# A change to a kernel

A Trainium2 kernel in Tile for eight cores. Each change is traced through the code before it is run; then its result is given, and at the end why.

## The inputs

From the reference program:

~~~python
D_MODEL = 1024
BATCH = 1
SEQ = 1024
DEPTH = 1
HEAD_DIM = 64
ROPE_THETA = 10000.0
NORM_EPS = 1e-6
NEG_INF = -1e30
BIG = 1e4
NSA_HEADS = 8
NSA_KV_HEADS = 2
NSA_GROUP = NSA_HEADS // NSA_KV_HEADS
CMP_BLOCK = 32
CMP_STRIDE = 16
CMP_HIDDEN = 256
SLC_BLOCK = 64
SLC_TOPN = 8
SLC_LOCAL = 2
WINDOW = 512
NSA_QCHUNK = 64
DSA_HEADS = 8
IDX_HEADS = 4
IDX_DIM = 64
DSA_TOPK_MAX = 256
DSA_QCHUNK = 128
D_FF = -(-8 * D_MODEL // (3 * 256)) * 256
IN_SPLIT = (
    NSA_HEADS * HEAD_DIM,
    NSA_KV_HEADS * HEAD_DIM,
    NSA_KV_HEADS * HEAD_DIM,
    NSA_KV_HEADS * HEAD_DIM,
    NSA_KV_HEADS * HEAD_DIM,
    NSA_KV_HEADS * HEAD_DIM,
    NSA_KV_HEADS * HEAD_DIM,
    3 * NSA_HEADS,
    DSA_HEADS * HEAD_DIM,
    HEAD_DIM,
    HEAD_DIM,
    IDX_HEADS * IDX_DIM,
    IDX_DIM,
    IDX_HEADS,
    2 * D_MODEL,
)
D_IN = sum(IN_SPLIT)
kernel_name = 'hybrid_nsa_dsa_gated_block'
_drawn_inputs = setup_float32
def setup_float32(seed: int = 0) -> dict:
    key = jax.random.key(0)
    ks = jax.random.split(key, 17)
    f32 = jnp.float32
    def w(k, shape, fan_in):
        return jax.random.normal(k, shape, f32) * fan_in ** -0.5
    def gain(k, shape):
        return 1.0 + 0.05 * jax.random.normal(k, shape, f32)
    return {
        'x': jax.random.normal(ks[0], (BATCH, SEQ, D_MODEL), f32),
        'norm_mix': gain(ks[1], (DEPTH, D_MODEL)),
        'w_in': w(ks[2], (DEPTH, D_MODEL, D_IN), D_MODEL),
        'cmp_pos_k': 0.1 * jax.random.normal(ks[3], (DEPTH, CMP_BLOCK, HEAD_DIM), f32),
        'cmp_w1_k': w(ks[4], (DEPTH, CMP_BLOCK * HEAD_DIM, CMP_HIDDEN), CMP_BLOCK * HEAD_DIM),
        'cmp_w2_k': w(ks[5], (DEPTH, CMP_HIDDEN, HEAD_DIM), CMP_HIDDEN),
        'cmp_pos_v': 0.1 * jax.random.normal(ks[6], (DEPTH, CMP_BLOCK, HEAD_DIM), f32),
        'cmp_w1_v': w(ks[7], (DEPTH, CMP_BLOCK * HEAD_DIM, CMP_HIDDEN), CMP_BLOCK * HEAD_DIM),
        'cmp_w2_v': w(ks[8], (DEPTH, CMP_HIDDEN, HEAD_DIM), CMP_HIDDEN),
        'w_branch_nsa': w(ks[9], (DEPTH, NSA_HEADS * HEAD_DIM, D_MODEL), NSA_HEADS * HEAD_DIM),
        'w_branch_dsa': w(ks[10], (DEPTH, DSA_HEADS * HEAD_DIM, D_MODEL), DSA_HEADS * HEAD_DIM),
        'w_out': w(ks[11], (DEPTH, D_MODEL, D_MODEL), D_MODEL),
        'norm_ffn': gain(ks[12], (DEPTH, D_MODEL)),
        'w_gate': w(ks[13], (DEPTH, D_MODEL, D_FF), D_MODEL),
        'w_up': w(ks[14], (DEPTH, D_MODEL, D_FF), D_MODEL),
        'w_down': w(ks[15], (DEPTH, D_FF, D_MODEL), D_FF),
        'norm_final': gain(ks[16], (D_MODEL,)),
    }
def setup_float32(seed=0):
    import zlib
    import numpy as np
    out = dict(_drawn_inputs(seed))
    spreads = {}
    factors = {'norm_mix': 3.323, 'cmp_pos_k': 8.0, 'cmp_pos_v': 3.856, 'norm_ffn': 3.703}
    for name, (base, spread) in spreads.items():
        noise = np.random.default_rng([zlib.crc32(name.encode()), seed]).standard_normal(out[name].shape)
        drawn = base * np.exp(spread * noise) if base else spread * noise
        out[name] = __import__('jax').numpy.asarray(drawn.astype(out[name].dtype))
    for name, factor in factors.items():
        out[name] = (out[name] * factor).astype(out[name].dtype)
    return out
def setup_inputs():
    return {k: jnp.asarray(v).astype(jnp.bfloat16) for k, v in setup_float32(0).items()}
~~~

## The kernel

This version passes the check below. Parts that the changes do not touch are left out, as marked.

~~~python
import ml_dtypes
import numpy as np
from concourse import bass, mybir
from concourse.libnrt import PhysicalAddress, get_dma_mask_from_physical
from concourse.replica_groups import logical_to_physical_core_id
F32 = mybir.dt.float32
F16 = mybir.dt.float16
BF = mybir.dt.bfloat16
U16 = mybir.dt.uint16
I32 = mybir.dt.int32
AF = mybir.ActivationFunctionType
OP = mybir.AluOpType
AX = mybir.AxisListType
NEG = -30000.0
S = 1024
TOPK = 256
def input_shard_spec():
    return {}
def _tables():
    half = 32
    inv = (10000.0 ** (-np.arange(half, dtype=np.float32) / half)).astype(np.float32)
    ang = np.arange(S, dtype=np.float32)[:, None] * inv[None, :]
# ... lines 23 to 35 left out
    add = np.where(~adm, -1e30, np.where(forced, 1e4, 0.0)).astype(np.float32)
    hmr = np.tile((np.arange(4)[None, :] == (np.arange(128) // 32)[:, None]).astype(np.float32), (8, 1))
    io8 = np.tile(np.arange(1, 9, dtype=np.float32)[None, :], (1024, 1))
# ... lines 39 to 54 left out
    for pp in range(128):
        e4[pp, pp // 32, :, pp % 32] = 1.0
    ident = np.eye(128, dtype=np.float16)
    par = np.zeros((128, 2, 64), np.float16)
    for pp in range(128):
        par[pp, pp % 2, pp // 2] = 1.0
    pick = np.zeros((128, 2, 2, 32), np.float16)
    for pp in range(128):
        h, i = pp // 32, pp % 32
        pick[pp, h % 2, h // 2, i] = 1.0
    c16 = np.concatenate([ident, e4.reshape(128, 512), par.reshape(128, 128), pick.reshape(128, 128)], axis=1)
    return cs, small.astype(np.float32), cneg, c16, kst.reshape(512, S), qst
def kernel(tc, ins, outs):
# ... lines 68 to 79 left out
    P_ = tc.tile_pool(name="persist", bufs=1)
    W_ = tc.tile_pool(name="wts", bufs=9)
    PS_ = tc.tile_pool(name="ps", bufs=1, space=bass.MemoryType.PSUM)
    AT = tc.tile_pool(name="att", bufs=1, side="right")
    with P_ as sb, W_ as wp, PS_ as ps:
        at = AT.__enter__()
        EP = tc.tile_pool(name="early", bufs=1)
# ... lines 87 to 90 left out
        def wload(view, shape, wp=wp, ahead=2):
            t = wp.tile([128, 4096], BF, name="w", tag="w")
            n = shape[0] * shape[1]
            v = t[:, 0:n].rearrange("p (k c) -> p k c", k=shape[0])
            hk = shape[0] // 2
            for a, b in ((0, hk), (hk, shape[0])) if n > 2048 else ((0, shape[0]),):
                d = sp.dma_start(out=v[:, a:b, :], in_=view[:, a:b, :])
                if len(wq) >= ahead:
                    tc.add_manual_dep(d.ins, wq[-ahead].ins.name, dep, reason="pace")
                wq.append(d)
            return v
        def big(name="big"):
            return ps.tile([128, 1024], F32, name=name, tag="big", bufs=2)
        def bank(name="st"):
            return ps.tile([128, 512], F32, name=name, tag="st", bufs=3)
        def trb(shape, dt=F16, name="tr"):
            return ps.tile(shape, dt, name=name, tag="st", bufs=3)
        def bc(ap, axis, shape):
            return ap.unsqueeze(axis).to_broadcast(shape)
        xk = tp.tile([128, 1024], BF, name="xk", tag="a1")
        xq = sb.tile([128, 1024], BF, name="xq")
        sp.dma_start(out=xk[:], in_=x[bass.ds(pid * 128, 128), :])
        gmix = tp.tile([128, 1024], BF, name="gmix", tag="a2")
# ... lines 114 to 116 left out
        c16 = sb.tile([128, 896], F16, name="c16")
        sp.dma_start(out=c16[:], in_=d_c16[:, :])
        csk = tp.tile([128, 96], F32, name="csk")
        small = sb.tile([128, 205], F32, name="small")
        cneg = at.tile([128, 1024], F16, name="cneg")
        r2 = at.tile([128, 8, 640], F16, name="r2")
        qall = at.tile([128, 6, 512], F16, name="qall")
        qtail = at.tile([128, 2, 256], F16, name="qtail")
        ident = c16[:, 0:128]
        E4 = c16[:, 128:640]
        par = c16[:, 640:768].rearrange("p (a b) -> p a b", a=2)
# ... lines 128 to 134 left out
        eps = sb.tile([128, 1], F32, name="eps")
        pool.memset(eps[:], 1e-6)
        warm0 = sb.tile([128, 1], F32, name="warm0")
        act.activation(out=warm0[:], in_=eps[:], func=AF.Sqrt)
        def wcols(a, b):
            return w_in.rearrange("(k p) c -> p k c", p=128)[:, :, a:b]
# ... lines 141 to 146 left out
        w2 = tp.tile([128, 2, 2, 64], BF, name="w2")
        post = tp.tile([128, 2, 16], BF, name="post")
# ... lines 149 to 159 left out
        for c in range(2):
            sp.dma_start(out=qtail[64:128, c, :], in_=d_qst[:, 512:768])
        wG = [wload(wcols(2268 + 512 * c, 2268 + 512 * (c + 1)), (8, 512)) for c in range(4)]
        wbr = [wload(ins[n][0].rearrange("(k p) c -> p k c", p=128), (4, 1024)) for n in ("w_branch_nsa", "w_branch_dsa")]
        wo_v = ins["w_out"][0].rearrange("(k p) c -> p k c", p=128)
        wo = [wload(wo_v[:, 4 * a:4 * a + 4, :], (4, 1024)) for a in range(2)]
        def rsqrt_(ss, tag, newton):
            y = tp.tile([128, 4], F32, name="rs_y", tag=tag + "y")
            act.activation(out=y[:, 0:1], in_=ss, func=AF.Sqrt, scale=1.0 / 1024, bias=eps[:, 0:1])
            dve.reciprocal(out=y[:, 1:2], in_=y[:, 0:1])
            if not newton:
                return y[:, 1:2]
            v = tp.tile([128, 1], F32, name="rs_v", tag=tag + "v")
            dve.tensor_scalar(out=v[:], in0=ss, scalar1=1.0 / 1024, scalar2=1e-6, op0=OP.mult, op1=OP.add)
            dve.scalar_tensor_tensor(out=y[:, 2:3], in0=y[:, 1:2], scalar=v[:, 0:1], in1=y[:, 1:2], op0=OP.mult, op1=OP.mult)
            dve.tensor_scalar(out=y[:, 2:3], in0=y[:, 2:3], scalar1=-0.5, scalar2=1.5, op0=OP.mult, op1=OP.add)
            dve.tensor_tensor(out=y[:, 3:4], in0=y[:, 2:3], in1=y[:, 1:2], op=OP.mult)
            return y[:, 3:4]
        def mm(out, terms, first=True, last=True):
            n = len(terms)
            for i, (l, r_) in enumerate(terms):
                pe.matmul(out, lhsT=l, rhs=r_, start=(first and i == 0), stop=(last and i == n - 1), skip_group_check=True)
        def rope(dst, z, cs, nh, eng=None, after=None):
            dve = eng or nc.vector
            t2 = tp.tile([128, 8, 64], F32, name="ropet", tag="xT1k" if eng else "ropet", bufs=1)
# ... lines 185 to 188 left out
            if after is not None:
                tc.add_manual_dep(i0.ins, after.ins.name, nosync, reason="order")
# ... lines 191 to 194 left out
        MS = tc.manual_schedule(engines={mybir.EngineType.PE, mybir.EngineType.Activation, mybir.EngineType.DVE})
        MS.__enter__()
        sums, gained, his, los = {}, {}, {}, {}
        T = {}
        def n_sum(tag, xsrc):
            junk = tp.tile([128, 1024], BF, name="junk", tag="junk")
            sums[tag] = tp.tile([128, 1], F32, name="ss", tag=tag + "ss")
            act.activation(out=junk[:], in_=xsrc, func=AF.Square, accum_out=sums[tag][:])
        def n_gain(tag, xsrc):
            gained[tag] = tp.tile([128, 1024], F32, name="xg", tag="rl", bufs=2)
            pool.tensor_tensor(out=gained[tag][:], in0=xsrc, in1=gmix[:], op=OP.mult)
        def n_hi(tag, r, xsrc):
            his[tag] = tp.tile([128, 1024], F16, name="hi", tag="xhi" + tag)
            dve.scalar_tensor_tensor(out=his[tag][:], in0=xsrc, scalar=r, in1=gmix[:], op0=OP.mult, op1=OP.mult)
        def n_lo(tag, r):
            los[tag] = tp.tile([128, 1024], F16, name="lo", tag="xlo" + tag)
            dve.scalar_tensor_tensor(out=los[tag][:], in0=gained[tag][:], scalar=r, in1=his[tag][:], op0=OP.mult, op1=OP.subtract)
        def n_T(src, a, tag, copy):
            pt = ps.tile([128, 8, 128], F16, name="xT", tag="st", bufs=3)
            for k in range(8):
                pe.transpose(out=pt[:, k, :], in_=src[:, 128 * k:128 * k + 128], identity=ident)
            d = (at if (a, tag) == (0, "q") else tp).tile([128, 8, 128], F16, name="xT%d%s" % (a, tag), tag="xT%d%s" % (a, tag))
            for k in (0, 4):
                copy(out=d[:, k:k + 4, :], in_=pt[:, k:k + 4, :])
            return d
        rk = tp.tile([128, 8, 64], F32, name="rk", tag="a3")
        sendi = tp.tile([128, 128], F16, name="sendi")
        send1 = tp.tile([128, 384], F16, name="send1")
        send2 = tp.tile([64, 5, 128], F16, name="send2")
        send3 = tp.tile([128, 5, 65], F16, name="send3")
        pool.memset(send3[:, :, 64:65], 1.0)
        ri = at.tile([128, 8, 128], F16, name="ri")
        r1 = tp.tile([128, 8, 384], F16, name="r1")
        r3 = at.tile([128, 8, 325], F16, name="r3")
        CC = tc.collective(replica_groups=[list(range(8))], shared_outs=[ri[:], r1[:], r2[0:64, :, :], r3[:]], sems=4)
# ... lines 230 to 242 left out
        zx = bank("zx")
        mm(zx[:, 0:64], [(kh[:, k, :], wI[:, k, 384:448]) for k in range(8)] + [(kl[:, k, :], wI[:, k, 384:448]) for k in range(8)])
        n_lo("q", rQ)
        qh = n_T(his["q"], 0, "q", act.copy)
        rope(rk[:, 0:1, :], zx[:, 0:64].rearrange("p (h d) -> p h d", d=64), csk[:], 1)
        ikp = tp.tile([128, 2, 64], F16, name="ikp")
        dve.tensor_copy(out=ikp[:, 0, :], in_=rk[:, 0, :])
        dve.tensor_tensor(out=ikp[:, 1, :], in0=rk[:, 0, :], in1=ikp[:, 0, :], op=OP.subtract)
        ql = n_T(los["q"], 1, "q", act.copy)
        ptk = trb([128, 128], name="ptk")
        pe.transpose(out=ptk[:], in_=ikp[:].rearrange("p a d -> p (a d)"), identity=ident)
        act.copy(out=sendi[:], in_=ptk[:])
        cc.remote_dma_broadcast_einops(ri[:], sendi[:], remote_sem=s0, repeat="R p f -> S p R f")
        zi = bank("zi")
        mm(zi[:, 0:256], [(qh[:, k, :], wI[:, k, 128:384]) for k in range(8)] + [(ql[:, k, :], wI[:, k, 128:384]) for k in range(8)])
        zg = trb([128, 32], F32, name="zg")
        mm(zg[:, 0:4], [(qh[:, k, :], wI[:, k, 448:452]) for k in range(8)] + [(ql[:, k, :], wI[:, k, 448:452]) for k in range(8)])
        zk = bank("zk")
        mm(zk[:, 0:256], [(kh[:, k, :], wK0[:, k, 0:256]) for k in range(8)], last=False)
        mm(zk[:, 0:128], [(kl[:, k, :], wK0[:, k, 0:128]) for k in range(8)], first=False)
        riq = tp.tile([128, 8, 64], F32, name="riq", tag="rq", bufs=2)
        rope(riq[:, 0:4, :], zi[:, 0:256].rearrange("p (h d) -> p h d", d=64), csq, 4)
        iq3 = tp.tile([128, 2, 4, 64], F16, name="iq3")
        dve.tensor_copy(out=iq3[:, 0, :, :], in_=riq[:, 0:4, :])
        dve.tensor_tensor(out=iq3[:, 1, :, :], in0=riq[:, 0:4, :], in1=iq3[:, 0, :, :], op=OP.subtract)
        iw = tp.tile([128, 4], F32, name="iw")
        dve.tensor_copy(out=iw[:], in_=zg[:, 0:4])
        iqT = tp.tile([128, 4, 128], F16, name="iqT")
        iqL = tp.tile([128, 4, 128], F16, name="iqL")
        for part, dst in ((0, iqT), (1, iqL)):
            pq = bank("pq")
            for h in range(4):
                for a in range(2):
                    pe.matmul(pq[64 * a:64 * a + 64, 128 * h:128 * h + 128], lhsT=iq3[:, part, h, :], rhs=ident, start=True, stop=True, skip_group_check=True)
            act.copy(out=dst[:].rearrange("p h t -> p (h t)"), in_=pq[:])
        z0 = zk[:, 0:256].rearrange("p (h d) -> p h d", d=64)
        kcp = tp.tile([128, 6, 64], F16, name="kcp")
        act.copy(out=kcp[:, 4:6, :], in_=z0[:, 2:4, :])
        zk2 = big("zk2")
        mm(zk2[:, 512:640], [(kh[:, k, :], wI[:, k, 0:128]) for k in range(8)])
        mm(zk2[:, 0:256], [(kh[:, k, :], wK0[:, k, 256:512]) for k in range(8)])
        rope(rk[:, 1:3, :], z0[:, 0:2, :], csk[:], 2)
        dve.tensor_copy(out=kcp[:, 0:2, :], in_=rk[:, 1:3, :])
        dve.tensor_tensor(out=kcp[:, 2:4, :], in0=rk[:, 1:3, :], in1=kcp[:, 0:2, :], op=OP.subtract)
        mm(zk2[:, 256:512], [(kh[:, k, :], wK1[:, k, 0:256]) for k in range(8)])
        ptc = trb([128, 6, 64], F32, name="ptc")
        for c in range(6):
            for a in range(2):
# ... lines 291 to 294 left out
        kz = tp.tile([128, 5, 64], F32, name="kz", tag="kz")
# ... lines 296 to 299 left out
        k16 = tp.tile([128, 5, 64], F16, name="k16")
# ... lines 301 to 303 left out
        score = at.tile([128, 1024], F32, name="score")
        def index_mm(h):
            pi = big("pi")
            for c in range(2):
                mm(pi[:, 512 * c:512 * c + 512], [(iqT[:, h, :], ikT[:, 4 * c:4 * c + 4, :]), (iqL[:, h, :], ikT[:, 4 * c:4 * c + 4, :])])
            rl = tp.tile([128, 1024], F32, name="rl", tag="rl", bufs=2)
            act.activation(out=rl[:], in_=pi[:], func=AF.Relu)
            if h == 0:
                dve.tensor_scalar(out=score[:], in0=rl[:], scalar1=iw[:, 0:1], scalar2=None, op0=OP.mult)
            else:
                dve.scalar_tensor_tensor(out=score[:], in0=rl[:], scalar=iw[:, h:h + 1], in1=score[:], op0=OP.mult, op1=OP.add)
# ... lines 315 to 319 left out
        index_mm(2)
        pkt = trb([64, 5, 128], name="pkt")
        for c in range(5):
            pe.transpose(out=pkt[:, c, :], in_=k16[:, c, :], identity=ident)
        act.copy(out=send2[:], in_=pkt[:])
        cc.remote_dma_broadcast_einops(r2[0:64, :, :], send2[:].rearrange("p c f -> p (c f)"), remote_sem=s2, repeat="R p f -> S p R f")
# ... lines 326 to 332 left out
        V = r3[:].rearrange("p r (c d) -> p r c d", c=5)
        ROUNDS = 12
        ra = at.tile([128, 1], F32, name="ra")
        sn = at.tile([128, 1024], F32, name="sn")
        s16 = at.tile([128, 1024], F16, name="s16")
        nb0 = at.tile([128, 1], F32, name="nb0")
        pool.memset(nb0[:], 0.0)
        pre0 = at.tile([128, 1], F32, name="pre0")
        pool.memset(pre0[:], -0.5)
        cnt0 = at.tile([128, 1], F32, name="cnt0")
        rs_ = {"u": nb0, "pre": pre0, "k": 0}
        def normalise_scores():
            dve.tensor_reduce(out=ra[:], in_=score[:], axis=AX.X, op=OP.max, apply_absolute_value=True)
            dve.tensor_scalar(out=ra[:], in0=ra[:], scalar1=1e-30, scalar2=None, op0=OP.max)
            dve.reciprocal(out=ra[:], in_=ra[:])
            dve.scalar_tensor_tensor(out=sn[:], in0=score[:], scalar=ra[:, 0:1], in1=cneg, op0=OP.mult, op1=OP.add)
        def rnd():
            k = rs_["k"]
            assert k < ROUNDS
            rs_["k"] = k + 1
            sj = at.tile([128, 1024], F16, name="sj", tag="sj")
            cnt = at.tile([128, 1], F32, name="cnt", tag="cnt", bufs=2) if k else cnt0
            act.activation(out=sj[:], in_=(s16 if k else sn)[:], func=AF.Sign, scale=2.0 ** max(k - 1, 0), bias=rs_["u"][:, 0:1], accum_out=cnt[:])
            u = at.tile([128, 1], F32, name="u", tag="u", bufs=2)
            pool.tensor_scalar(out=u[:], in0=cnt[:], scalar1=float(2 * TOPK - S), scalar2=rs_["pre"][:, 0:1], op0=OP.is_lt, op1=OP.add)
            pre = at.tile([128, 1], F32, name="pre", tag="pre", bufs=2)
            pool.tensor_scalar(out=pre[:], in0=u[:], scalar1=2.0, scalar2=-0.5, op0=OP.mult, op1=OP.add)
            rs_["u"], rs_["pre"] = u, pre
        zq_ = tp.tile([128, 1024], F16, name="zeq", tag="a1")
        zr = tp.tile([128, 1024], F16, name="zrank", tag="a2")
        n0 = at.tile([128, 1], F32, name="n0")
        def zeros_0():
            dve.tensor_scalar(out=zq_[:], in0=sn[:], scalar1=0.0, scalar2=None, op0=OP.is_equal)
        def zeros_a():
            dve.tensor_tensor_scan(out=zr[:], data0=zq_[:], data1=zq_[:], initial=1024.0, op0=OP.add, op1=OP.max)
        def zeros_w():
            dve.tensor_scalar(out=n0[:], in0=zr[:, 1023:1024], scalar1=cnt0[:, 0:1], scalar2=2.0, op0=OP.subtract, op1=OP.mult)
            dve.tensor_scalar(out=n0[:], in0=n0[:], scalar1=1024.0, scalar2=None, op0=OP.add)
            dve.scalar_tensor_tensor(out=zq_[:], in0=zr[:], scalar=-4.0, in1=zq_[:], op0=OP.mult, op1=OP.mult)
        def zeros_b():
            dve.scalar_tensor_tensor(out=sn[:], in0=zq_[:], scalar=n0[:, 0:1], in1=sn[:], op0=OP.add, op1=OP.min)
        KO = [0, 256, 768, 1536, 2560]
        KD = at.tile([128, 2560], F16, name="KD")
# ... lines 376 to 379 left out
        def topk():
            hi_ = at.tile([128, 1], F32, name="hi_")
            dve.tensor_scalar(out=hi_[:], in0=rs_["u"][:], scalar1=-2.0 ** (1 - ROUNDS), scalar2=2.0 ** -ROUNDS, op0=OP.mult, op1=OP.add)
            zk_ = at.tile([128, 1024], F16, name="zk_")
            need = at.tile([128, 1], F32, name="need")
            dve.tensor_scalar(out=zk_[:], in0=s16[:], scalar1=hi_[:, 0:1], scalar2=0.0, op0=OP.is_gt, op1=OP.add, accum_out=need[:])
            dve.scalar_tensor_tensor(out=score[:], in0=zk_[:], scalar=-8.0, in1=sn[:], op0=OP.mult, op1=OP.add)
            t8 = at.tile([128, 8], F32, name="t8")
# ... lines 388 to 391 left out
            o8 = at.tile([128, 8], F32, name="o8")
            th = at.tile([128, 1], F32, name="th")
# ... lines 394 to 399 left out
        qFh = tp.tile([64, 8, 128], F16, name="qFh")
        qFl = tp.tile([64, 8, 128], F16, name="qFl")
        qlo = tp.tile([128, 8, 64], F16, name="qlo")
        def q_mm(name, terms):
            zqs[name] = bank("zq" + name)
            mm(zqs[name][:], terms)
        def q_rope(name):
            rqs[name] = tp.tile([128, 8, 64], F32, name="rq", tag="rq", bufs=2)
            rope(rqs[name][:], zqs[name][:].rearrange("p (h d) -> p h d", d=64), csq, 8)
            q16s[name] = tp.tile([128, 8, 64], F16, name="q16", tag="q16", bufs=2)
            dve.tensor_copy(out=q16s[name][:], in_=rqs[name][:])
        def q_out_f32(name):
            hold["zs"] = zs = tp.tile([128, 8, 64], F32, name="zs", tag="xT0k")
            act.copy(out=zs[:].rearrange("p h d -> p (h d)"), in_=zqs[name][:])
        def q_rope_pool(name):
            rqs[name] = tp.tile([128, 8, 64], F32, name="rq", tag="rq", bufs=2)
            rope(rqs[name][:], hold["zs"][:], csq, 8, eng=pool)
            q16s[name] = tp.tile([128, 8, 64], F16, name="q16", tag="q16", bufs=2)
            pool.tensor_copy(out=q16s[name][:], in_=rqs[name][:])
        def q_all():
            for g in range(2):
                dve.tensor_copy(out=qall[0:64, g, :].rearrange("p (j h i) -> p h j i", j=4, h=4),
                                in_=qFh[:, 4 * g:4 * g + 4, :].rearrange("p h (j i) -> p h j i", j=4))
        def q_turn(src):
            pt = trb([64, 8, 128], name="pt")
            for h in range(8):
                pe.transpose(out=pt[:, h, :], in_=src[:, h, :], identity=ident)
            return pt
        def q_out(pt, c, g):
            act.copy(out=qall[0:64, c + g, :].rearrange("p (j h i) -> p h j i", j=4, h=4),
                     in_=pt[:, 4 * g:4 * g + 4, :].rearrange("p h (j i) -> p h j i", j=4))
        th_a = tp.tile([128, 24], F32, name="th_a")
        ga = tp.tile([128, 24], F16, name="ga")
        ga32 = tp.tile([128, 24], F32, name="ga32")
        gtmp = tp.tile([128, 24, 4], F32, name="gtmp")
        gsel = at.tile([128, 4, 3, 2], F32, name="gsel")
        zgs = []
        hold = {}
        def gate_0():
            zgs.append(trb([128, 24], F32, name="zga"))
            mm(zgs[0][:], [(qh[:, k, :], wK1[:, k, 256:280]) for k in range(8)])
        def gate_a():
            act.activation(out=th_a[:], in_=ga32[:], func=AF.Tanh, scale=0.5)
        def gate_a2():
            dve.tensor_scalar(out=ga[:], in0=th_a[:], scalar1=0.5, scalar2=0.5, op0=OP.mult, op1=OP.add)
        def gate_b():
            hold["pg"] = trb([128, 4, 24], F32, name="pg")
            for j in range(4):
                pe.matmul(hold["pg"][:, j, :], lhsT=E4[:, 128 * j:128 * j + 128], rhs=ga[:], start=True, stop=True, skip_group_check=True)
        def gate_out():
            dve.tensor_tensor(out=gtmp[:], in0=hold["pg"][:].rearrange("p j (a h) -> p (j a) h", h=4), in1=bc(hm, 1, [128, 24, 4]), op=OP.mult)
            dve.tensor_reduce(out=gsel[:].rearrange("p j b g -> p (j b g)"), in_=gtmp[:], axis=AX.X, op=OP.add)
        sg = sb.tile([128, 2048], F16, name="sg")
        pgms = {}
        def gm(c, half):
            if half == 0:
                pgms[c] = bank("pgm")
            mm(pgms[c][:], [(qh[:, k, :], wG[c][:, k, :]) for k in range(4 * half, 4 * half + 4)], first=half == 0, last=half == 1)
        def gm_out(c):
            act.activation(out=sg[:, 512 * c:512 * c + 512], in_=pgms[c][:], func=AF.Tanh, scale=0.5)
        phs, pbs, bias = {}, {}, {}
        gel = tp.tile([128, 4, 128], F32, name="gel", tag="a3")
        g16 = tp.tile([128, 4, 128], F16, name="g16")
        glo = tp.tile([128, 2, 128], F16, name="glo")
        def c_bias(a):
            pb = ps.tile([128, 4], F32, name="pb", tag="o", bufs=1)
            for hc in range(2):
                mm(pb[:, hc:hc + 1], [(w1[a][:, l, 128 * hc:128 * hc + 128], post[:, a, l:l + 1]) for l in range(16)])
            bias[a] = tp.tile([128, 2], F32, name="bias%d" % a)
            pbs[a] = pb
        def c_bias_out(a):
            dve.tensor_copy(out=bias[a][:], in_=pbs[a][:, 0:2])
        def c_mm(a, hc):
            if hc == 0:
                phs[a] = bank("ph")
            terms = [(l, c0) for l in range(16) for c0 in ((0, 2) if a == 0 else (4,))]
            for i, (l, c0) in enumerate(terms):
                o = phs[a][:, 256 * hc:256 * hc + 256].rearrange("p (g n) -> p g n", g=2)[:, :, (1 if l < 8 else 0):(65 if l < 8 else 64)]
                mv = r1[:].rearrange("p r (c m e) -> p c r m e", c=6, e=8)[:, c0:c0 + 2, :, :, l % 8]
                pe.matmul(o.rearrange("p g (r m) -> p g r m", r=8), lhsT=w1[a][:, l, 128 * hc:128 * hc + 128], rhs=mv,
                          start=(i == 0), stop=(i == len(terms) - 1), skip_group_check=True)
        def c_gelu(a):
            for hc in range(2):
                act.activation(out=gel[:, 2 * a + hc, 0:126].rearrange("p (g n) -> p g n", g=2),
                               in_=phs[a][:, 256 * hc:256 * hc + 256].rearrange("p (g n) -> p g n", g=2)[:, :, 1:64],
                               func=AF.Gelu_apprx_tanh, bias=bias[a][:, hc:hc + 1])
        def c_round(a):
            dve.tensor_copy(out=g16[:, 2 * a:2 * a + 2, 0:126], in_=gel[:, 2 * a:2 * a + 2, 0:126])
            if a == 0:
                dve.tensor_tensor(out=glo[:, :, 0:126], in0=gel[:, 0:2, 0:126], in1=g16[:, 0:2, 0:126], op=OP.subtract)
        kch = tp.tile([64, 2, 64], F16, name="kch")
        kcl = tp.tile([64, 2, 64], F16, name="kcl")
        pool.memset(kch[:], 0.0)
        pool.memset(kcl[:], 0.0)
        vcs = tp.tile([64, 2, 64], F16, name="vcs")
        def c_keys():
            hold["pkc"] = trb([64, 512], F32, name="pkc")
            mm(hold["pkc"][:, 0:126], [(w2[:, 0, hc, :], s_[:, hc, 0:126]) for hc in range(2) for s_ in (g16, glo)])
        def c_keys_out():
            pk_ = hold["pkc"][:, 0:126].rearrange("p (g n) -> p g n", g=2)
            dve.tensor_copy(out=kch[:, :, 0:63], in_=pk_)
            dve.tensor_tensor(out=kcl[:, :, 0:63], in0=pk_, in1=kch[:, :, 0:63], op=OP.subtract)
        def c_values():
            hold["pvc"] = trb([64, 128], F32, name="pvc")
            for g in range(2):
                mm(hold["pvc"][0:63, 64 * g:64 + 64 * g], [(g16[:, 2 + hc, 63 * g:63 * g + 63], w2[:, 1, hc, :]) for hc in range(2)])
        def c_values_out():
            act.copy(out=vcs[0:63, :, :], in_=hold["pvc"][0:63, :].rearrange("p (g d) -> p g d", g=2))
        sc = tp.tile([128, 8, 64], F32, name="sc", tag="xT0k")
        mxc = tp.tile([128, 8], F32, name="mxc")
        ec = tp.tile([128, 8, 64], F32, name="ec", tag="xT1k")
        zc = tp.tile([128, 8], F32, name="zc")
        pc16 = tp.tile([128, 8, 64], F16, name="pc16")
        pcs = tp.tile([128, 2, 64], F32, name="pcs")
        bs = tp.tile([128, 2, 16], F32, name="bs")
        selb = tp.tile([128, 2, 16], F32, name="selb")
        m8 = tp.tile([128, 2, 8], F32, name="m8")
        sadd = tp.tile([128, 2, 64], F16, name="sadd")
        pool.memset(sadd[:], 0.0)
        acc = at.tile([128, 2, 4, 64], F32, name="acc")
        pT = tp.tile([64, 2, 512], F16, name="pT", tag="xhik")
        pos = []
        def cmp_scores():
            hold["psc"] = psc = bank("psc")
            for h in range(8):
                g = h // 4
                mm(psc[:, 64 * h:64 * h + 64], [(qFh[:, h, :], kch[:, g, :]), (qFl[:, h, :], kch[:, g, :]), (qFh[:, h, :], kcl[:, g, :])])
        def cmp_mask():
            dve.tensor_tensor(out=sc[:], in0=hold["psc"][:].rearrange("p (h n) -> p h n", h=8), in1=bc(cmask, 1, [128, 8, 64]), op=OP.add)
        def cmp_max():
            dve.tensor_reduce(out=mxc[:], in_=sc[:], axis=AX.X, op=OP.max)
            dve.tensor_tensor(out=sc[:], in0=sc[:], in1=bc(mxc[:], 2, [128, 8, 64]), op=OP.subtract)
        def cmp_exp():
            act.activation(out=ec[:], in_=sc[:], func=AF.Exp, scale=0.125)
# ... lines 534 to 548 left out
        def slc_mm(g):
            hold["pse%d" % g] = bank("pse")
            pe.matmul(hold["pse%d" % g][64:128, :], lhsT=sadd[:, g, :], rhs=E4, start=True, stop=True, skip_group_check=True)
        def slc_out(g):
            act.copy(out=qall[64:96, 2 + g, :], in_=hold["pse%d" % g][64:96, :])
        def cmp_round():
            pool.tensor_copy(out=pc16[:], in_=ec[:])
        def cmp_turn():
            hold["ppt"] = trb([64, 8, 128], name="ppt")
            for h in range(8):
                pe.transpose(out=hold["ppt"][:, h, :], in_=pc16[:, h, :], identity=ident)
        def cmp_turn_out():
            for g in range(2):
                act.copy(out=pT[:, g, :].rearrange("p (j h i) -> p h j i", j=4, h=4),
                         in_=hold["ppt"][:, 4 * g:4 * g + 4, :].rearrange("p h (j i) -> p h j i", j=4))
        def cmp_pv():
            hold["po"] = po = bank("po")
            for g in range(2):
                for j in range(4):
                    pe.matmul(po[:, 64 * (4 * g + j):64 * (4 * g + j) + 64], lhsT=pT[0:63, g, 128 * j:128 * j + 128], rhs=vcs[0:63, g, :], start=True, stop=True, skip_group_check=True)
        def cmp_out():
            for g in range(2):
                hold["ct%d" % g] = t = at.tile([128, 4, 64], F16, name="ct", tag="ct", bufs=2)
                dve.tensor_tensor(out=t[:], in0=hold["po"][:, 256 * g:256 * g + 256].rearrange("p (j d) -> p j d", j=4),
                                  in1=bc(gsel[:, :, 0, g], 2, [128, 4, 64]), op=OP.mult)
        def cmp_add():
            for g in range(2):
                pool.tensor_tensor(out=acc[:, g, :, :], in0=acc[:, g, :, :], in1=hold["ct%d" % g][:], op=OP.add)
        zst = [at.tile([128, 4, 65], F16, name="zst%d" % a) for a in range(6)]
# ... lines 578 to 580 left out
        def keys(kind, kc, j, k0, k1, K):
            if kind == "dsa":
                return KD[0:K, KO[j] + k0:KO[j] + k1]
            return kT[0:K, kc, k0 // 128:k1 // 128, :]
        def pieces(kind, qi, j, k0, k1):
            c = slice(128 * j, 128 * j + 128)
            if kind == "dsa":
                return [(k0, k1, qall[:, qi, c], 128)]
# ... lines 589 to 599 left out
        def s_mm(b, j):
            kind, qi, kc, _ = BL[b]
            lo_k = max(0, 256 * (j - 2)) if kind == "win" else 0
            n = 256 * (j + 1) - lo_k
            t = hold["s", b, j] = (bank if j < 2 else big)("s%d" % j)
            for a in range(0, n, 512):
                for k0, k1, q, K in pieces(kind, qi, j, lo_k + a, lo_k + min(n, a + 512)):
                    pe.matmul(t[:, k0 - lo_k:k1 - lo_k], lhsT=q, rhs=keys(kind, kc, j, k0, k1, K), start=True, stop=True, skip_group_check=True)
        def s_max(b, j):
            n = 256 * (j + 1) - (max(0, 256 * (j - 2)) if BL[b][0] == "win" else 0)
            dve.tensor_reduce(out=zst[b][:, j, 64:65], in_=hold["s", b, j][:, 0:n], axis=AX.X, op=OP.max, negate=True)
        def r_mm(b):
            pr = hold["r", b] = trb([65, 512], F32, name="pr")
            for j in range(4):
                pe.matmul(pr[:, 128 * j:128 * j + 128], lhsT=zst[b][:, j, :], rhs=ident, start=True, stop=True, skip_group_check=True)
        def r_out(b):
            kind, qi, _, _ = BL[b]
            act.copy(out=qall[64:65, qi, :], in_=hold["r", b][64:65, :])
            if kind == "win":
                act.copy(out=qtail[64:65, qi, :], in_=hold["r", b][64:65, 256:512])
        def j_end(b, p):
            return min(4, p + 3) if BL[b][0] == "win" else 4
# ... lines 622 to 636 left out
                            m += 1
                        q = qall[0:96, qi, 128 * j:128 * (j + m - i)]
                    pe.matmul(s_[:, e, 128 * (j - p):128 * (j - p + m - i)], lhsT=keys(kind, kc, j, 128 * kt, 128 * kt + 128, K),
                              rhs=q, start=True, stop=True, skip_group_check=True)
                    i = m
        def t_exp(b, p):
            w = 128 * (j_end(b, p) - p)
            pt = hold["p", b, p] = at.tile([128, 2, 512], F16, name="pt", tag="pt", bufs=3)
            act.activation(out=pt[:, :, 0:w], in_=hold["t", b, p][:, :, 0:w], func=AF.Exp, scale=0.125)
        def t_pv(b, p):
            if p == 0:
                hold["o", b] = ps.tile([128, 4, 65], F32, name="o", tag="o", bufs=1)
            o_, pt = hold["o", b], hold["p", b, p]
            for e in range(2):
                for j in range(p, j_end(b, p)):
                    pe.matmul(o_[:, j, :], lhsT=pt[:, e, 128 * (j - p):128 * (j - p) + 128], rhs=V[:, 2 * p + e, BL[b][2], :],
                              start=(p == 0 and e == 0 and j == 0), stop=(p == 3 and e == 1), skip_group_check=True)
        def t_fin(b):
            rz = at.tile([128, 4], F32, name="rz", tag="rz", bufs=2)
            dve.reciprocal(out=rz[:], in_=hold["o", b][:, :, 64])
            BL[b][3](hold["o", b], rz)
        def fin_nsa(branch, g, last):
            def f(o_, rz):
                dve.tensor_tensor(out=rz[:], in0=rz[:], in1=gsel[:, :, branch, g], op=OP.mult)
                if not last:
                    dve.tensor_tensor(out=acc[:, g, :, :], in0=o_[:, :, 0:64], in1=bc(rz[:], 2, [128, 4, 64]), op=OP.mult)
                    return
                t = at.tile([128, 4, 64], F16, name="ft", tag="ft", bufs=2)
                dve.tensor_tensor(out=t[:], in0=o_[:, :, 0:64], in1=bc(rz[:], 2, [128, 4, 64]), op=OP.mult)
                hold["ft%d" % g] = t
            return f
        def oa_add(g):
            pool.tensor_tensor(out=oa[:, g, :, :], in0=acc[:, g, :, :], in1=hold["ft%d" % g][:], op=OP.add)
        def fin_dsa(g):
            def f(o_, rz):
                dve.tensor_tensor(out=ob[:, g, :, :], in0=o_[:, :, 0:64], in1=bc(rz[:], 2, [128, 4, 64]), op=OP.mult)
            return f
        def to_T(o, g):
            hold["poT"] = po_ = bank("poT")
            for j in range(4):
                for a in range(2):
                    pe.matmul(po_[64 * a:64 * a + 64, 0:256].rearrange("p (c t) -> p c t", c=2)[:, :, 32 * j:32 * j + 32],
                              lhsT=o[:, g, j, :], rhs=pick[:, a, :], start=True, stop=True, skip_group_check=True)
            return po_
        def to_T_out(po_, d, g):
            act.copy(out=d[:, 2 * g:2 * g + 2, :].rearrange("p c t -> p (c t)"), in_=po_[:, 0:256])
        def branch_nsa():
            hold["py"] = py = big("py")
            for c in range(2):
                mm(py[:, 512 * c:512 * c + 512], [(oaT[:, k, :], wbr[0][:, k, 512 * c:512 * c + 512]) for k in range(4)])
        def branch_nsa_out():
            dve.scalar_tensor_tensor(out=m1[:], in0=sg[:, 0:1024], scalar=1.0, in1=hold["py"][:], op0=OP.add, op1=OP.mult)
        BL = ([("win", g, 2 + g, fin_nsa(2, g, False)) for g in range(2)] + [("slc", 2 + g, g, fin_nsa(1, g, True)) for g in range(2)]
              + [("dsa", 4 + g, 4, fin_dsa(g)) for g in range(2)])
        pys, ph2, half = {}, {}, [slice(512 * c, 512 * c + 512) for c in range(2)]
        def py_mm(c, k):
            if k == 0:
                pys[c] = bank("py%d" % c)
            mm(pys[c][:], [(obT[:, k + e, :], wbr[1][:, k + e, half[c]]) for e in range(2)], first=k == 0, last=k == 2)
        def m2_a(c):
            dve.scalar_tensor_tensor(out=m2[:, half[c]], in0=sg[:, 1024 + 512 * c:1536 + 512 * c], scalar=1.0, in1=pys[c][:], op0=OP.add, op1=OP.mult)
        def m2_b(c):
            dve.tensor_tensor(out=m2[:, half[c]], in0=m2[:, half[c]], in1=m1[:, half[c]], op=OP.add)
        def turn(src, c, idn, dt):
            pt = hold["turn", c] = trb([128, 4, 128], dt=dt, name="ptT")
            for k in range(4):
                pe.transpose(out=pt[:, k, :], in_=src[:, 512 * c + 128 * k:512 * c + 128 * k + 128], identity=idn)
        def turn_sum(a, b, c):
            pt = hold["turn", c] = trb([128, 4, 128], dt=F32, name="ptS")
            for k in range(4):
                cs_ = slice(512 * c + 128 * k, 512 * c + 128 * k + 128)
                mm(pt[:, k, :], [(a[:, cs_], ident), (b[:, cs_], ident)])
        def turn_out(dst, c):
            (dve.tensor_copy if c else act.copy)(out=dst[:, 4 * c:4 * c + 4, :], in_=hold["turn", c][:])
        def out_mm(c, a):
            if a == 0:
                ph2[c] = bank("pho%d" % c)
            mm(ph2[c][:], [(mgT[:, k, :], wo[a][:, k % 4, half[c]]) for k in range(4 * a, 4 * a + 4)], first=a == 0, last=a == 1)
        def res(c):
            dve.scalar_tensor_tensor(out=hres[:, half[c]], in0=ph2[c][:], scalar=0.5, in1=xq[:, half[c]], op0=OP.mult, op1=OP.add)
        def res_gain(c):
            dve.tensor_tensor(out=hg[:, half[c]], in0=hres[:, half[c]], in1=gffn[:, half[c]], op=OP.mult)
        normalise_scores()
        rnd()
        gate_0()
        dve.tensor_copy(out=ga32[:], in_=zgs[0][:])
        act.copy(out=s16[:], in_=sn[:])
        q_mm("a", [(qh[:, k, :], wQa[:, k, :]) for k in range(8)] + [(ql[:, k, :], wQa[:, k, :]) for k in range(8)])
        q_rope("a")
        q_mm("b", [(qh[:, k, :], wQb[:, k, :]) for k in range(8)])
        zeros_0()
        c_mm(0, 0)
        pta = q_turn(q16s["a"])
        dve.tensor_copy(out=qFh[:], in_=pta[:])
        rnd()
        q_all()
        c_bias(0)
        c_mm(0, 1)
        rnd()
        q_out_f32("b")
        pool.tensor_tensor(out=qlo[:], in0=rqs["a"][:], in1=q16s["a"][:], op=OP.subtract)
        c_bias_out(0)
        rnd()
        c_gelu(0)
        pool.tensor_copy(out=qtail[0:64, :, :], in_=qall[0:64, 0:2, 256:512])
        pool.tensor_copy(out=qall[0:64, 2:4, :], in_=qall[0:64, 0:2, :])
        s_mm(0, 0)
        s_mm(0, 1)
        zeros_a()
        s_mm(0, 2)
        s_max(0, 1)
        s_max(0, 2)
        rnd()
        c_round(0)
        s_mm(1, 3)
        ptl = q_turn(qlo)
        dve.tensor_copy(out=qFl[:], in_=ptl[:])
        gate_a()
        s_max(0, 0)
        rnd()
# ... lines 757 to 796 left out
        t_exp(0, 3)
        pt = q_turn(q16s["b"])
        q_out(pt, 4, 0)
        q_out(pt, 4, 1)
        t_mm(1, 1)
        t_mm(1, 0)
# ... lines 803 to 891 left out
        W2_ = tc.tile_pool(name="wts2", bufs=6, reuse_waits="tile")
        w2p = W2_.__enter__()
        LP = tc.tile_pool(name="late", bufs=1, reuse_waits="tile")
        tp = LP.__enter__()
        oa = tp.tile([128, 2, 4, 64], F16, name="oa")
        ob = tp.tile([128, 2, 4, 64], F16, name="ob")
        m1 = tp.tile([128, 1024], F16, name="m1")
# ... lines 899 to 901 left out
        gffn = tp.tile([128, 1024], BF, name="gffn")
        pool.dma_start(out=gffn[:], in_=ins["norm_ffn"][0:1, :].to_broadcast([128, 1024]))
        gfin = tp.tile([128, 1024], BF, name="gfin")
# ... lines 905 to 909 left out
        for a in range(6):
            nk = 4 if a < 5 else 2
            ffw.append((wd_v[:, 4 * a:4 * a + nk, :], (nk, 1024)))
        ffw = [wload(v, sh, wp=w2p if 3 <= i < 9 else wp, ahead=3 if i >= 3 else 2) for i, (v, sh) in enumerate(ffw)]
        oaT = tp.tile([128, 4, 128], F16, name="oaT")
        obT = tp.tile([128, 4, 128], F16, name="obT")
        m2 = tp.tile([128, 1024], F16, name="m2")
        mgT = tp.tile([128, 8, 128], F16, name="mgT")
# ... lines 918 to 932 left out
        t_pv(3, 0)
        t_pv(3, 1)
        t_mm(4, 0)
        oa_add(0)
        t_exp(3, 3)
        s_mm(5, 0)
        t_pv(3, 2)
        s_max(5, 0)
        t_pv(3, 3)
        t_mm(4, 3)
        s_max(5, 1)
        t_mm(4, 1)
        t_exp(4, 0)
        pa0 = to_T(oa, 0)
        t_exp(4, 3)
        r_mm(5)
        t_fin(3)
        t_exp(4, 1)
        r_out(5)
        t_mm(4, 2)
        oa_add(1)
        t_pv(4, 0)
        to_T_out(pa0, oaT, 0)
        t_pv(4, 1)
        t_exp(4, 2)
        t_mm(5, 1)
        t_mm(5, 0)
        t_exp(5, 1)
        t_pv(4, 2)
        t_exp(5, 0)
        t_pv(4, 3)
        t_mm(5, 3)
        pa1 = to_T(oa, 1)
        t_mm(5, 2)
        t_fin(4)
        t_exp(5, 2)
        t_pv(5, 0)
        t_pv(5, 1)
        t_exp(5, 3)
        t_pv(5, 2)
        pb0 = to_T(ob, 0)
        to_T_out(pa1, oaT, 1)
        t_pv(5, 3)
        branch_nsa()
        t_fin(5)
        pb1 = to_T(ob, 1)
        to_T_out(pb0, obT, 0)
        branch_nsa_out()
        py_mm(0, 0)
        to_T_out(pb1, obT, 1)
        py_mm(0, 2)
        py_mm(1, 0)
        py_mm(1, 2)
        m2_a(0)
        m2_a(1)
        AT.__exit__(None, None, None)
        L2 = tc.tile_pool(name="late2", bufs=1, side="right", reuse_waits="tile")
        l2 = L2.__enter__()
        hres = l2.tile([128, 1024], F32, name="hres")
        hg = tp.tile([128, 1024], BF, name="hg")
        hT = tp.tile([128, 8, 128], BF, name="hT")
        identb = sb.tile([128, 128], BF, name="identb")
        pool.tensor_copy(out=identb[:], in_=ident)
        junk2 = l2.tile([128, 1024], BF, name="junk2")
        ss2 = l2.tile([128, 2], F32, name="ss2")
        ssh = l2.tile([128, 1], F32, name="ssh")
        turn_sum(m2, m1, 0)
        turn_out(mgT, 0)
        turn_sum(m2, m1, 1)
        turn_out(mgT, 1)
        out_mm(0, 0)
        out_mm(0, 1)
        out_mm(1, 0)
        res(0)
        res_gain(0)
        for k in range(4, 8):
            if k == 6:
                turn(hg, 0, identb[:], BF)
                dve.tensor_copy(out=hT[:, 0:4, :], in_=hold["turn", 0][:])
            mm(ph2[1][:], [(mgT[:, k, :], wo[1][:, k % 4, half[1]])], first=False, last=k == 7)
        res(1)
        res_gain(1)
        pf0 = big("pf")
        up_ = lambda e, a, b: mm(pf0[:, 512 * e:512 * e + 512], [(hT[:, k, :], ffw[e][:, k, :]) for k in range(a, b)], first=a == 0, last=b == 8)
        up_(0, 0, 4)
        up_(1, 0, 2)
        turn(hg, 1, identb[:], BF)
        turn_out(hT, 1)
        up_(1, 2, 4)
        up_(0, 4, 8)
        up_(1, 4, 8)
        for c in range(2):
            act.activation(out=junk2[:, half[c]], in_=hres[:, half[c]], func=AF.Square, accum_out=ss2[:, c:c + 1])
        dve.tensor_tensor(out=ssh[:], in0=ss2[:, 0:1], in1=ss2[:, 1:2], op=OP.add)
        MS.__exit__(None, None, None)
        rh = rsqrt_(ssh[:], "ffn", False)
        tp = l2
        ones32 = tp.tile([128, 128], F32, name="ones32")
        pool.memset(ones32[:], 1.0)
        dg = tp.tile([128, 128], F32, name="dg")
        dve.tensor_scalar(out=dg[:], in0=ident, scalar1=rh, scalar2=None, op0=OP.mult)
        rhB = tp.tile([128, 128], F32, name="rhB")
        OC = ((0, 256), (256, 640), (640, 1024))
        every = [tp.tile([128, 8, hi - lo], BF, name="every%d" % c) for c, (lo, hi) in enumerate(OC)]
        snd = tp.tile([128, 1024], BF, name="snd")
        snds = [snd[:, lo:hi] for lo, hi in OC]
        OCC = tc.collective(replica_groups=[list(range(8))], shared_outs=[e[:] for e in every], sems=len(OC))
        oc = OCC.__enter__()
        ffa = tp.tile([128, 2816], F16, name="ffa")
        aT = tp.tile([128, 22, 128], F16, name="aT")
        DC = ((0, 512), (512, 832), (832, 1024))
        dn = lambda c, a, b: [(aT[:, k, :], ffw[12 + k // 4][:, k % 4, DC[c][0]:DC[c][1]]) for k in range(a, b)]
        for c in range(6):
            n = 512 if c < 5 else 256
            wg, wu = ffw[2 * c], ffw[2 * c + 1]
            if c:
                nf = n // 128
                pf = big("pf")
                for e, w in enumerate((wg, wu)):
                    for f in range(nf):
                        mm(pf[:, 512 * e + 128 * f:512 * e + 128 * f + 128], [(w[:, k, 128 * f:128 * f + 128], hT[:, k, :]) for k in range(8)])
                rb = bc(rhB[:], 1, [128, nf, 128])
                fv = lambda t: t.rearrange("p (f r) -> p f r", f=nf)
                gs = tp.tile([128, 512], F32, name="gs", tag="gs", bufs=2)
                sl = tp.tile([128, 512], F32, name="sl", tag="sl", bufs=2)
# ... lines 1058 to 1061 left out
                if c == 5:
                    pd0 = bank("pd0")
                    mm(pd0[:], dn(0, 0, 20), last=False)
                continue
            pf = pf0
            sl = tp.tile([128, 512], F32, name="sl", tag="sl", bufs=2)
            act.activation(out=sl[:, 0:n], in_=pf[:, 0:n], func=AF.Silu, scale=rh)
            dve.scalar_tensor_tensor(out=ffa[:, 512 * c:512 * c + n], in0=pf[:, 512:512 + n], scalar=rh, in1=sl[:, 0:n], op0=OP.mult, op1=OP.mult)
            pt = trb([128, 4, 128], name="paT")
            for k in range(n // 128):
                pe.transpose(out=pt[:, k, :], in_=ffa[:, 512 * c + 128 * k:512 * c + 128 * k + 128], identity=ident)
            dve.tensor_copy(out=aT[:, 4 * c:4 * c + n // 128, :], in_=pt[:, 0:n // 128, :])
            prB = bank("prB")[:, 0:128]
            mm(prB, [(ones32[:], dg[:])])
            act.copy(out=rhB[:], in_=prB)
        warm = tp.tile([128, 1], F32, name="warm")
        act.activation(out=warm[:], in_=sl[:, 0:1], func=AF.Square)
        act.activation(out=warm[:], in_=warm[:], func=AF.Sqrt)
        ss3 = tp.tile([128, 8], F32, name="ss3")
        hgf = tp.tile([128, 832], F32, name="hgf")
        for c, (lo, hi) in enumerate(DC):
            cs_ = slice(lo, hi)
            pd = (bank("pd%d" % c) if c else pd0)[:, 0:hi - lo]
            mm(pd, dn(c, 0 if c else 20, 22), first=c > 0)
            dve.tensor_tensor(out=hres[:, cs_], in0=pd, in1=hres[:, cs_], op=OP.add)
            dve_or_pool = pool if c == 0 else dve
            if c < 2:
                dve_or_pool.tensor_tensor(out=hgf[:, cs_], in0=hres[:, cs_], in1=gfin[:, cs_], op=OP.mult)
                act.activation(out=junk2[:, cs_], in_=hres[:, cs_], func=AF.Square, accum_out=ss3[:, c:c + 1])
                dve.tensor_scalar(out=ss3[:, 3 + c:4 + c], in0=ss3[:, c:c + 1], scalar1=1.0 / 1024, scalar2=ss3[:, 3:4] if c else 1e-6, op0=OP.mult, op1=OP.add)
            else:
                dve.scalar_tensor_tensor(out=junk2[:, cs_], in0=hres[:, cs_], scalar=1.0, in1=hres[:, cs_], op0=OP.mult, op1=OP.mult, accum_out=ss3[:, 2:3])
        act.activation(out=ss3[:, 5:6], in_=ss3[:, 2:3], func=AF.Sqrt, scale=1.0 / 1024, bias=ss3[:, 4:5])
        dve.reciprocal(out=ss3[:, 6:7], in_=ss3[:, 5:6])
# ... lines 1096 to 1122 left out
    def __enter__(self):
        return self
    def __exit__(self, *a):
        return False
~~~

## The check

Each version is built for the chip and then run in the instruction-level simulator with its race detector on. The run must end, and the outputs must be finite and agree with the reference within bounds. A version can fail by a data race, a semaphore race, a deadlock, NaN or inf, wrong values, a read of memory that it has not written, or a refusal by the build. The simulator fills memory that was never written with NaN and refuses most reads of bytes that still belong to an earlier tile. Tile gives a tile its slot at its first write; tiles of one tag take their slots in the order in which the code first writes them, while other ready work may be reordered; a deadlock over slots is found when the kernel is built. The race detector takes semaphore waits and drains, with what follows from them, as order. Queue order serves between TensorE's matmuls and transposes, except in the row-tile case below; on another engine it does not order a compute instruction's write after an earlier compute instruction's read, whatever the distance. It also counts as data races, when nothing orders them, two engines on one PSUM bank and 32-partition quadrant, reads included; two matmuls from different row tiles of one tiling mode into one bank and quadrant; and two Pool instructions in which different Q7 cores both read or both write the same 16 partitions, the cores being counted from each operand's start partition. A wait on an engine's compute instruction covers its earlier compute instructions. Most reads of SBUF or PSUM bytes last written under another tensor's name are refused, padding included.

## Change 1, to the kernel above

~~~diff
--- before.py
+++ after.py
@@ -451,10 +451,13 @@
             dve.tensor_reduce(out=gsel[:].rearrange("p j b g -> p (j b g)"), in_=gtmp[:], axis=AX.X, op=OP.add)
         sg = sb.tile([128, 2048], F16, name="sg")
         pgms = {}
+        def mmT(out, w, xT, nk, fs, col):
+            for f in fs:
+                mm(out[:, 128 * f:128 * f + 128], [(w[:, k, col + 128 * f:col + 128 * f + 128], xT[:, k, :]) for k in range(nk)])
         def gm(c, half):
             if half == 0:
                 pgms[c] = bank("pgm")
-            mm(pgms[c][:], [(qh[:, k, :], wG[c][:, k, :]) for k in range(4 * half, 4 * half + 4)], first=half == 0, last=half == 1)
+            mmT(pgms[c], wG[c], qh, 8, range(2 * half, 2 * half + 2), 0)
         def gm_out(c):
             act.activation(out=sg[:, 512 * c:512 * c + 512], in_=pgms[c][:], func=AF.Tanh, scale=0.5)
         phs, pbs, bias = {}, {}, {}
@@ -682,8 +685,7 @@
             act.copy(out=d[:, 2 * g:2 * g + 2, :].rearrange("p c t -> p (c t)"), in_=po_[:, 0:256])
         def branch_nsa():
             hold["py"] = py = big("py")
-            for c in range(2):
-                mm(py[:, 512 * c:512 * c + 512], [(oaT[:, k, :], wbr[0][:, k, 512 * c:512 * c + 512]) for k in range(4)])
+            mmT(py, wbr[0], oaT, 4, range(8), 0)
         def branch_nsa_out():
             dve.scalar_tensor_tensor(out=m1[:], in0=sg[:, 0:1024], scalar=1.0, in1=hold["py"][:], op0=OP.add, op1=OP.mult)
         BL = ([("win", g, 2 + g, fin_nsa(2, g, False)) for g in range(2)] + [("slc", 2 + g, g, fin_nsa(1, g, True)) for g in range(2)]
@@ -692,20 +694,15 @@
         def py_mm(c, k):
             if k == 0:
                 pys[c] = bank("py%d" % c)
-            mm(pys[c][:], [(obT[:, k + e, :], wbr[1][:, k + e, half[c]]) for e in range(2)], first=k == 0, last=k == 2)
+            mmT(pys[c], wbr[1], obT, 4, range(k, k + 2), 512 * c)
         def m2_a(c):
             dve.scalar_tensor_tensor(out=m2[:, half[c]], in0=sg[:, 1024 + 512 * c:1536 + 512 * c], scalar=1.0, in1=pys[c][:], op0=OP.add, op1=OP.mult)
         def m2_b(c):
-            dve.tensor_tensor(out=m2[:, half[c]], in0=m2[:, half[c]], in1=m1[:, half[c]], op=OP.add)
+            dve.tensor_tensor(out=mgT[:].rearrange("p k r -> p (k r)")[:, half[c]], in0=m2[:, half[c]], in1=m1[:, half[c]], op=OP.add)
         def turn(src, c, idn, dt):
             pt = hold["turn", c] = trb([128, 4, 128], dt=dt, name="ptT")
             for k in range(4):
                 pe.transpose(out=pt[:, k, :], in_=src[:, 512 * c + 128 * k:512 * c + 128 * k + 128], identity=idn)
-        def turn_sum(a, b, c):
-            pt = hold["turn", c] = trb([128, 4, 128], dt=F32, name="ptS")
-            for k in range(4):
-                cs_ = slice(512 * c + 128 * k, 512 * c + 128 * k + 128)
-                mm(pt[:, k, :], [(a[:, cs_], ident), (b[:, cs_], ident)])
         def turn_out(dst, c):
             (dve.tensor_copy if c else act.copy)(out=dst[:, 4 * c:4 * c + 4, :], in_=hold["turn", c][:])
         def out_mm(c, a):
@@ -984,6 +981,7 @@
         py_mm(1, 0)
         py_mm(1, 2)
         m2_a(0)
+        m2_b(0)
         m2_a(1)
         AT.__exit__(None, None, None)
         L2 = tc.tile_pool(name="late2", bufs=1, side="right", reuse_waits="tile")
@@ -996,10 +994,7 @@
         junk2 = l2.tile([128, 1024], BF, name="junk2")
         ss2 = l2.tile([128, 2], F32, name="ss2")
         ssh = l2.tile([128, 1], F32, name="ssh")
-        turn_sum(m2, m1, 0)
-        turn_out(mgT, 0)
-        turn_sum(m2, m1, 1)
-        turn_out(mgT, 1)
+        m2_b(1)
         out_mm(0, 0)
         out_mm(0, 1)
         out_mm(1, 0)
~~~

### Trace

1. Hunks in order.
 - `mmT` is new: per feature block f it writes a 128-column slice of a PSUM tile, with the weight as `lhsT` and the activation as `rhs`.
 - `gm` now splits features rather than the contraction; it touches `pgms[c]` (tag "st"), `wG[c]`, `qh`.
 - `branch_nsa` makes eight feature blocks in `py` (tag "big", two banks) from `oaT`, `wbr[0]`.
 - `py_mm` makes blocks `range(k, k + 2)` in `pys[c]` (tag "st") from `obT`, `wbr[1]`.
 - `m2_b` writes `mgT` instead of `m2`.
 - `turn_sum` is deleted, with its two "st" tiles and the two `turn_out(mgT, c)` calls.
 - `m2_b(0)` is called after `m2_a(0)`; `m2_b(1)` goes where the turns stood.

2. Geometry of `mmT`. In `gm(0, 0)`: nk=8, fs=0,1. For f=0, `lhsT = wG[0][:, k, 0:128]` is [128 d, 128 features] and `rhs = qh[:, k, :]` is [128 d, 128 tokens], so the output is features by tokens at columns 0:128. f=1 fills 128:256. `gm(0, 1)` gives f=2,3, columns 256:512. All 512 columns are filled by the time `gm_out(0)` reads them, provided both halves are called before it as before; those calls fall in left-out lines. The output is 128 fp32 columns within one 2 KiB bank. `lhsT` in bf16 with an f16 `rhs` already occurs in `c_mm` with `w1` and `r1`, so the operands are legal.

3. Do several start flags in one bank destroy sums? Each group of eight matmuls runs to its end before the next f begins inside `mmT`. The Trainium skill's PSUM page says `first_mm` clears bits, not data, over the bank and quadrants; a finished group therefore keeps its values. If other PE work falls between the halves of `gm`, each half is made of closed groups, so nothing is left open. The concern ends there.

4. `branch_nsa`: f runs 0..7, k runs 0..3. f=3 ends at column 512, and f=4 starts the second bank of the 4 KiB "big" tile, so no block straddles a bank. It reads `oaT[:, 0:4, :]`. The writers are `to_T_out(pa0, oaT, 0)` (chunks 0,1) and `to_T_out(pa1, oaT, 1)` (chunks 2,3), both written ahead of `branch_nsa()` in the code. All four chunks exist. `sg` and `py` now share the features-by-tokens layout: column 128f+r in `sg[:, 0:1024]` matches the same column in `py`, so `m1` is consistent.

5. `py_mm`, first trip, `py_mm(0, 0)`: the call is `mmT(pys[0], wbr[1], obT, 4, range(0, 2), 0)`. For f=0 the list is `[(w[:, k, 0:128], xT[:, k, :]) for k in range(4)]`, which reads `obT[:, 0]`, `obT[:, 1]`, `obT[:, 2]` and `obT[:, 3]`. The earlier body read `obT[:, k + e, :]` for e in 0,1, hence only chunks 0 and 1 on this call. Which chunks are written at that point?

6. The printed sequence is `pb1 = to_T(ob, 1)`, `to_T_out(pb0, obT, 0)`, `branch_nsa_out()`, `py_mm(0, 0)`, `to_T_out(pb1, obT, 1)`, `py_mm(0, 2)`. `to_T_out` writes `d[:, 2 * g:2 * g + 2, :]`; with g=0 that is chunks 0,1, with g=1 chunks 2,3. So `py_mm(0, 0)` comes between the two writes and its k=2 and k=3 matmuls name 256 columns of `obT` that no earlier printed line writes. `obT` is made by `obT = tp.tile([128, 4, 128], F16, name="obT")` in the "late" pool with no initial fill printed. Lines 918 to 932 are left out and follow that allocation; no printed line indicates a fill there.

7. Could the later copy be taken as the producer? Dependencies are tracked from the accesses in the order traced. The read is traced first, so the copy `to_T_out(pb1, obT, 1)` becomes a write after a read: it is made to wait for the matmuls, and the matmuls do not wait for it. PE, Activation and DVE also sit inside `tc.manual_schedule`, which is closed only later by `MS.__exit__`. The ordering thus fixes the bad case: chunks 2,3 are always read before being written under the name `obT`.

8. What those bytes hold: the "late" pool is opened after the early pool's use, with `reuse_waits="tile"`, so the bytes are either untouched (NaN fill) or last written under another tile's name. Both are refused or flagged as unwritten reads. The same call reads them for f=1 as well. `py_mm(0, 2)`, `py_mm(1, 0)` and `py_mm(1, 2)` come after the second copy and read complete data.

9. Remaining places. `m2_b(0)` follows `m2_a(0)` on VectorE and reads `m2[:, 0:512]` and `m1[:, 0:512]`, both written earlier under those names; the same-engine read-after-write gets its semaphore from Tile. It writes `mgT` chunks 0..3, the view [128, 1024] being contiguous. `m2_b(1)` fills chunks 4..7 before `out_mm(0, 0)` is traced. In `out_mm` `lhsT=mgT[:, k, :]` is features by tokens, the layout the deleted turns used to produce, so no transpose is missing. The sum is rounded once to f16, as the transposed copy was before.

10. Slots. Tag "st" has three buffers; around the edit the order was py0, py1, ptS, ptS, pho0, pho1 and becomes py0, py1, pho0, pho1. `pho0` takes the third slot in the rotation after the `pb1` bank is copied out, `pho1` the slot of `py0` after `m2_a(0)`. Every release is an instruction ahead of the need, so there is no cycle. No SBUF tile is added, so space does not grow.

11. Weighing: the layout, banks, deletion of the turns and slot order hold up. The one fault is the split of `py_mm`: halves now divide output features while each needs the whole contraction, and the first call precedes the write of `obT[:, 2:4, :]`. It occurs on every schedule and is met at that matmul, before any wrong number could reach an output. The forecast is a read of memory not yet written or still holding another tile's data.

Verdict before the run: it reads memory that it has not written, or goes out of bounds (chance of passing: 3 in 100).

### Result

The version read memory that it had not written, or went out of bounds.

~~~text
concourse.bass_interp.WorkerFailure: Worker process crashed during simulation: 1 (exit code 1), 2 (exit code 1), 3 (exit code 1), 4 (exit code 1), 5 (exit code 1), 6 (exit code 1), 7 (exit code 1), 8 (exit code 1)
Worker 1 raised RuntimeError: Attempt to read data for sbuf tensor obT_1533 (id: 225) accessed memory that's potentially conflicting with
- gtmp_549 (line 434, id: 95)
- g16_553 (line 465, id: 99)
~~~

## Trying a fix

Steps 5 to 8 found it: obT_1533 (id 225) is the half-written `obT` that `py_mm(0, 0)` reads; gtmp_549 (line 434, id 95) and g16_553 (line 465, id 99) are the earlier tiles on its bytes. The second copy has to come first.

~~~diff
--- before.py
+++ after.py
@@ -976,6 +976,6 @@
         to_T_out(pb0, obT, 0)
         branch_nsa_out()
+        to_T_out(pb1, obT, 1)
         py_mm(0, 0)
-        to_T_out(pb1, obT, 1)
         py_mm(0, 2)
         py_mm(1, 0)
~~~

With the copy of `pb1` traced before `py_mm(0, 0)`, all four `obT` chunks precede every read, and the feature split stays. PE and Activation keep their own orders, and the "st" tiles keep theirs: pb0, pb1, py0, py1, pho0, pho1. `oaT` is already whole at `branch_nsa()`. What remains is a fault hidden behind the crash, such as left-out calls of `gm` or a wrong layout; steps 2, 4 and 9 make that unlikely. Chance of passing: 92 in 100.

The patched version passed the check.

The pass confirms that the order of the second copy and `py_mm(0, 0)` was the fault and that it hid no second one; on a chip the patched version was not run. The patch cures it and keeps every hunk of the change. `py_mm(0, 0)` now waits for the copy of `pb1`, which every block over four chunks needs. The other calls of `mmT` printed needed no mending.

## Why change 1 failed

The rule, that most reads of bytes last written under another tensor's name are refused, comes from the check's statement; this matmul's read of `obT` is one of them. Before the change `obT[:, k + e, :]` with k = 0 read chunks 0 and 1 alone, so the second copy could follow that call.

A chip would be harmed too (not run): a dependency tracked in code order makes the later copy wait for the read, so the matmuls would multiply stale bytes into `pys[0]`.

The trace in hindsight. The forecast was right. Steps 5 and 6 decided it, and they hold. Step 8 left open whether the bytes were untouched or another tile's; the message shows that they were another tile's. Step 2 rested on left-out calls of `gm`, which the pass bears out, and step 6 on lines 918 to 932, where the message shows that nothing filled these bytes.

To carry over. When a matmul loop's split moves from the contraction to the output features, check that every contraction chunk is already written before the first partial call, since a call placed between two chunk copies now reads both.
